# A change to a kernel

A Trainium2 kernel in Tile. Each change is traced through the code before it is run; then its result is given, and at the end why.

## The inputs

From the reference program:

~~~python
D_MODEL = 2048
BATCH = 1
SEQ = 512
DEPTH = 2
MIX_WIDTH = 2048
CONV_WIDTH = 1024
CONV_KERNEL = 31
MOBA_HEADS = 8
MOBA_HEAD_DIM = 128
MOBA_WIDTH = MOBA_HEADS * MOBA_HEAD_DIM
MOBA_BLOCK = 256
MOBA_TOPK = 3
MOBA_QCHUNK = 32
EVEN_IN = 3 * CONV_WIDTH + 4 * MOBA_WIDTH
DSA_HEADS = 16
DSA_HEAD_DIM = 128
DSA_WIDTH = DSA_HEADS * DSA_HEAD_DIM
Q_LORA = 512
KV_LORA = 256
IDX_HEADS = 16
IDX_DIM = 64
DSA_TOPK_MAX = 256
DSA_QCHUNK = 128
ODD_IN = Q_LORA + KV_LORA + IDX_DIM + IDX_HEADS + DSA_WIDTH
N_EVEN = (DEPTH + 1) // 2
N_ODD = DEPTH // 2
EPS = 1e-6
kernel_name = 'hybrid_conformer_moba_dsa_block'
_drawn_inputs = setup_inputs
def setup_inputs(seed: int = 0) -> dict:
    key = jax.random.key(seed)
    ks = jax.random.split(key, 24)
    f32 = jnp.float32
    out_mult = (2.0 * DEPTH) ** -0.5
    def w(k, shape, fan_in, mult=1.0):
        return jax.random.normal(k, shape, f32) * (mult * fan_in ** -0.5)
    def gain(k, shape):
        return 1.0 + 0.02 * jax.random.normal(k, shape, f32)
    def bias(k, shape):
        return 0.02 * jax.random.normal(k, shape, f32)
    return {
        'x': jax.random.normal(ks[0], (BATCH, SEQ, D_MODEL), f32),
        'even_norm': gain(ks[1], (N_EVEN, D_MODEL)),
        'even_w_in': w(ks[2], (N_EVEN, D_MODEL, EVEN_IN), D_MODEL),
        'even_b_glu': bias(ks[3], (N_EVEN, 2 * CONV_WIDTH)),
        'even_w_dw': w(ks[4], (N_EVEN, CONV_KERNEL, CONV_WIDTH), CONV_KERNEL),
        'even_b_dw': bias(ks[5], (N_EVEN, CONV_WIDTH)),
        'even_conv_ln_g': gain(ks[6], (N_EVEN, CONV_WIDTH)),
        'even_conv_ln_b': bias(ks[7], (N_EVEN, CONV_WIDTH)),
        'even_w_pw': w(ks[8], (N_EVEN, CONV_WIDTH, CONV_WIDTH), CONV_WIDTH),
        'even_b_pw': bias(ks[9], (N_EVEN, CONV_WIDTH)),
        'even_w_out': w(ks[10], (N_EVEN, MIX_WIDTH, D_MODEL), MIX_WIDTH, out_mult),
        'odd_norm': gain(ks[11], (N_ODD, D_MODEL)),
        'odd_w_in': w(ks[12], (N_ODD, D_MODEL, ODD_IN), D_MODEL),
        'odd_q_norm': gain(ks[13], (N_ODD, Q_LORA)),
        'odd_w_qb': w(ks[14], (N_ODD, Q_LORA, DSA_WIDTH), Q_LORA),
        'odd_kv_norm': gain(ks[15], (N_ODD, KV_LORA)),
        'odd_w_uk': w(ks[16], (N_ODD, DSA_HEADS, DSA_HEAD_DIM, KV_LORA), DSA_HEAD_DIM),
        'odd_w_uv': w(ks[17], (N_ODD, DSA_HEADS, KV_LORA, DSA_HEAD_DIM), KV_LORA),
        'odd_w_iq': w(ks[18], (N_ODD, Q_LORA, IDX_HEADS * IDX_DIM), Q_LORA),
        'odd_ik_ln_g': gain(ks[19], (N_ODD, IDX_DIM)),
        'odd_ik_ln_b': bias(ks[20], (N_ODD, IDX_DIM)),
        'odd_w_out': w(ks[21], (N_ODD, DSA_WIDTH, D_MODEL), DSA_WIDTH, out_mult),
        'final_norm': gain(ks[22], (D_MODEL,)),
    }
def setup_inputs(seed=0):
    import zlib
    import numpy as np
    out = dict(_drawn_inputs(seed))
    spreads = {}
    factors = {'even_norm': 8.0,
     'even_b_glu': 8.0,
     'even_b_dw': 8.0,
     'even_conv_ln_g': 8.0,
     'even_conv_ln_b': 8.0,
     'even_b_pw': 8.0,
     'odd_norm': 6.607,
     'odd_q_norm': 8.0,
     'odd_kv_norm': 8.0,
     'odd_ik_ln_g': 8.0,
     'odd_ik_ln_b': 8.0,
     'final_norm': 2.824}
    for name, (base, spread) in spreads.items():
        noise = np.random.default_rng([zlib.crc32(name.encode()), seed]).standard_normal(out[name].shape)
        drawn = base * np.exp(spread * noise) if base else spread * noise
        out[name] = jnp.asarray(drawn.astype(out[name].dtype))
    for name, factor in factors.items():
        out[name] = (out[name] * factor).astype(out[name].dtype)
    return out
~~~

## The kernel

This version passes the check below.

~~~python
from contextlib import ExitStack
import concourse.bass as bass
import concourse.tile as tile
from concourse import mybir
F32 = mybir.dt.float32
F32R = mybir.dt.float32r
I32 = mybir.dt.int32
AF = mybir.ActivationFunctionType
OP = mybir.AluOpType
PSUM = bass.MemoryType.PSUM
DRAM = bass.MemoryType.DRAM
P = 128
T = 512
NT = T // P
DM = 2048
KC = DM // P
CW = 1024
NCW = CW // P
TAPS = 31
HE = 8
HO = 16
HI = 16
DI = 64
KTOP = 128
TKP = 4.0
GI = 4
PIECE = 512
EPS = 1e-6
SCALE = 128.0 ** -0.5
IWS = 1.0 / 32.0
BIG = 3.0e38
OUT = -3.4e38
CUT = -3.3e38
def f32(ap):
    return ap.bitcast(F32)
class Builder:
    def __init__(self, tc, ctx, d, out):
        self.tc = tc
        self.nc = tc.nc
        self.d = d
        self.out = out
        self.t = 30.0
        p = lambda name, **k: ctx.enter_context(tc.tile_pool(name=name, bufs=1, **k))
        self.sb = p("sb")
        self.ps = p("ps", space=PSUM)
        self.dr = p("dr", space=DRAM)
        self.n = 0
        self.marks = []
    def at(self, t):
        self.tc.cur_priority = int(1000 * max(t, 1.0))
    def name(self, s):
        self.n += 1
        return f"{s}_{self.n}"
    BUFS = dict(A1=16, A2=16, G=8, Y=16, T=8, C=8, tmp=4, p=2, wr=4, wh=3, wl=3, u=4, pt=8, row=2, col=24, m8=6)
    def s(self, tag, shape=(P, T), dt=F32):
        return self.sb.tile(list(shape), dt, tag=tag, name=self.name(tag), bufs=self.BUFS[tag])
    PB = dict(g=2, s=2, x=3, o=1)
    def psum(self, tag):
        return self.ps.tile([P, 512], F32, tag="ps" + tag, name=self.name("ps" + tag), bufs=self.PB[tag])
    def const(self, name, shape, dt=F32):
        return self.sb.tile(list(shape), dt, tag="k_" + name, name=name, bufs=1)
    def mm3(self, ps, lh, ll, rh, rl, start, stop, first=False):
        mm = self.nc.tensor.matmul
        if first:
            mm(ps, lh, rh, start=start, stop=False)
            mm(ps, lh, rl, start=False, stop=False)
            return mm(ps, ll, rh, start=False, stop=stop)
        i = mm(ps, lh, rl, start=start, stop=False)
        mm(ps, ll, rh, start=False, stop=False)
        mm(ps, lh, rh, start=False, stop=stop)
        return i
    def split(self, src, th, tl, scale=None):
        nc = self.nc
        if scale is None:
            i = nc.scalar.activation(th, src, AF.Copy)
            nc.vector.tensor_tensor(tl, src, f32(th), op=OP.subtract)
        else:
            i = nc.scalar.activation(th, src, AF.Copy, scale=scale)
            nc.vector.scalar_tensor_tensor(tl, src, scale, f32(th), op0=OP.mult, op1=OP.subtract)
        return getattr(i, "ins", i)
    LEAD = 8.0
    def weights(self, dram, t, tags=("wr", "wh", "wl"), queue=None):
        n = dram.shape[-1]
        self.at(t - self.LEAD)
        raw = self.s(tags[0], (P, PIECE))
        wh = self.s(tags[1], (P, PIECE), F32R)
        wl = self.s(tags[2], (P, PIECE), F32R)
        (queue or self.nc.sync).dma_start(raw[:, :n], dram)
        self.split(raw[:, :n], wh[:, :n], wl[:, :n])
        return wh, wl
    STEP = 0.65
    def gemm(self, dram, xs, m=P, tag="g", n=T):
        nk = len(xs)
        ps = self.psum(tag)
        t0 = self.t
        per = PIECE // P
        cuts = list(range(0, nk, per)) + [nk]
        for k0, k1 in zip(cuts, cuts[1:]):
            nkk = k1 - k0
            wh, wl = self.weights(dram[:, k0 * m:(k0 + nkk) * m], t0 + self.STEP * k0)
            for k in range(nkk):
                self.at(t0 + self.STEP * (k0 + k))
                xh, xl = xs[k0 + k]
                i = self.mm3(ps[:m, :n], wh[:, k * m:(k + 1) * m], wl[:, k * m:(k + 1) * m], xh, xl,
                         k0 + k == 0, k0 + k == nk - 1)
                if k0 + k == 0:
                    self.marks.append((i.ins.name, t0))
        self.t = t0 + self.STEP * nk
        self.at(self.t)
        return ps
    XSTEP = 2.0
    def gemm_three(self, drams):
        ps = [self.psum(t) for t in "gsx"]
        t0 = self.t
        cuts = (0, 1, 2, 4, 8, 12, 16)
        for k0, k1 in zip(cuts, cuts[1:]):
            w = [self.weights(dram[:, k0 * P:k1 * P], t0 + self.XSTEP * k0 if k0 else 9.5, ("C", "T", "pt"),
                              self.nc.scalar if k0 == 0 and i else None) for i, dram in enumerate(drams)]
            for k in range(k0, k1):
                self.at(t0 + self.XSTEP * k)
                xh, xl = self.xs[k]
                for i, (wh, wl) in enumerate(w):
                    ws = slice((k - k0) * P, (k - k0 + 1) * P)
                    self.mm3(ps[i], wh[:, ws], wl[:, ws], xh, xl, k == 0, k == KC - 1, first=k < 2)
        self.t = t0 + 33
        return ps
    def colsum(self, src, rows=P, m=P, at=lambda o: None, tag="u"):
        sh, sl = self.s(tag, dt=F32R)[:rows], self.s(tag, dt=F32R)[:rows]
        self.split(src[:rows], sh, sl)
        at(2)
        ps = self.psum("o")
        for i, a in enumerate((sl, sh)):
            self.nc.tensor.matmul(ps[:m, :], self.one[:rows, :m], a, start=i == 0, stop=i == 1)
        return ps[:m, :]
    def rms(self, dst, sq, n, rows=P, t=None, gap=1.0):
        nc = self.nc
        at = (lambda o: None) if t is None else (lambda o: self.at(t + gap * o))
        at(0)
        ps = self.colsum(sq, rows, rows, at)
        at(4)
        v, y = self.s("u")[:rows, :T], self.s("u")[:rows, :T]
        dst = dst[:rows]
        nc.vector.tensor_scalar(v, ps, 1.0 / n, EPS, op0=OP.mult, op1=OP.add)
        nc.scalar.activation(y, v, AF.Abs_reciprocal_sqrt)
        nc.vector.tensor_tensor(dst, y, y, op=OP.mult)
        nc.vector.scalar_tensor_tensor(dst, dst, -0.5, v, op0=OP.mult, op1=OP.mult)
        nc.vector.scalar_tensor_tensor(dst, dst, 1.5, y, op0=OP.add, op1=OP.mult)
        return None if t is None else t + 11
    def inv_rms(self, dst, sq, n, rows=P, t=None, cs=range(NT), gap=1.0, col=None):
        nc = self.nc
        at = (lambda o: None) if t is None else (lambda o: self.at(t + gap * o))
        at(0)
        sq = sq if isinstance(sq, list) else [sq]
        m = len(cs)
        ps = self.psum("o")
        for i, c in enumerate(cs):
            for j, a in enumerate(sq):
                nc.tensor.matmul(ps[:, i:i + 1], a[:rows, c * P:(c + 1) * P], self.ones[:rows, 0:1],
                                 start=j == 0, stop=j == len(sq) - 1)
        at(2)
        v, y = [self.s("m8", (P, 8))[:, :m] for _ in range(2)]
        r = self.s("m8", (P, 8))[:, :m] if col is None else col
        nc.vector.tensor_scalar(v, ps[:, :m], 1.0 / n, EPS, op0=OP.mult, op1=OP.add)
        nc.scalar.activation(y, v, AF.Sqrt)
        nc.vector.reciprocal(y, y)
        nc.vector.tensor_tensor(r, y, y, op=OP.mult)
        nc.vector.scalar_tensor_tensor(r, r, -0.5, v, op0=OP.mult, op1=OP.mult)
        nc.vector.scalar_tensor_tensor(r, r, 1.5, y, op0=OP.add, op1=OP.mult)
        dg = self.s("u")
        at(6)
        for i in range(m):
            nc.vector.tensor_scalar(dg[:, i * P:(i + 1) * P], self.ident, r[:, i:i + 1], None, op0=OP.mult)
        at(9)
        ps = self.psum("o")
        nc.tensor.matmul(ps[:, :m * P], self.ones, dg[:, :m * P], start=True, stop=True)
        if dst is None:
            return ps
        nc.scalar.activation(dst, ps, AF.Copy)
        return None if t is None else t + 11
    def attention(self, q, k, v, bias, ts, tt, tv, ptag="p"):
        nc = self.nc
        px = []
        for c in range(NT):
            w = P * (c + 1)
            self.at(ts(c))
            ps = self.psum("s")
            cs = slice(c * P, (c + 1) * P)
            self.mm3(ps[:, :w], q[0][:, cs], q[1][:, cs], k[0][:, :w], k[1][:, :w], True, True)
            p = self.s(ptag)
            mn, sm = self.s("col", (P, 1)), self.s("col", (P, 1))
            nc.vector.tensor_tensor_reduce(out=p[:, :w], in0=ps[:, :w], in1=bias(c), scale=1.0, scalar=-OUT,
                                           op0=OP.add, op1=OP.min, accum_out=mn)
            nc.scalar.activation(p[:, :w], p[:, :w], AF.Exp, bias=mn, scale=-1.0, accum_out=sm)
            nc.vector.reciprocal(sm, sm)
            nc.vector.tensor_scalar(p[:, :w], p[:, :w], sm, None, op0=OP.mult)
            self.at(tt(c))
            if c == 0:
                px = [self.psum("x") for _ in range(3)]
            for j in range(c + 1):
                b, o = BLOCK[j]
                o += (c - j) * P
                nc.tensor.transpose(px[b][:, o:o + P], p[:, j * P:(j + 1) * P], self.ident)
        parts = []
        for b in (0, 1):
            ph, pl = self.s("pt", dt=F32R), self.s("pt", dt=F32R)
            self.split(px[b], ph, pl)
            parts.append((ph, pl))
        hl = self.s("pt", dt=F32R)
        self.split(px[2][:, :256], hl[:, :256], hl[:, 256:])
        parts.append((hl[:, :256], hl[:, 256:]))
        self.at(tv)
        po = self.psum("o")
        for j in range(NT):
            b, o = BLOCK[j]
            vh, vl = v(j)
            n = T - j * P
            self.mm3(po[:, j * P:], vh, vl, parts[b][0][:, o:o + n], parts[b][1][:, o:o + n], j == 0, j == NT - 1)
        return po
    def setup(self):
        nc, d = self.nc, self.d
        self.at(0)
        idle = self.s("u", dt=F32R)
        nc.vector.memset(f32(idle), 0.0)
        warm = self.s("m8", (P, 8))
        nc.scalar.activation(warm, f32(idle[:, :8]), AF.Copy)
        ps = self.psum("o")
        for i in range(7):
            nc.tensor.matmul(ps, idle[:, :P], idle, start=True, stop=True)
        jp = self.s("tmp", (P, P), I32)
        nc.gpsimd.iota(jp, pattern=[[1, P]], base=0, channel_multiplier=-1)
        self.ident = self.const("ident", (P, P))
        nc.vector.tensor_scalar(self.ident, jp, 0.0, None, op0=OP.is_equal)
        self.cmask = self.const("cmask", (P, T))
        nc.vector.memset(self.cmask, 0.0)
        nc.vector.tensor_scalar(self.cmask[:, T - P:], jp, 0.0, BIG, op0=OP.is_gt, op1=OP.mult)
        self.ones = self.const("ones", (P, P))
        nc.vector.memset(self.ones, 1.0)
        self.one = self.const("one", (P, P), F32R)
        nc.scalar.activation(self.one, self.ones, AF.Copy)
        self.zero_pad = None
        self.cst = self.const("cst", (P, d["cst"].shape[-1]))
        self.xg = self.const("xg", (P, KC))
        self.at(0.5)
        nc.scalar.dma_start(self.xg, d["xg"])
        self.at(30)
        nc.sync.dma_start(self.cst, d["cst"])
        self.r = self.const("r", (P, T))
        self.rcol = self.const("rcol", (P, NT))
    def c(self, key, i=0, rows=P):
        o = COLS[key] + i
        return self.cst[:rows, o:o + 1]
    def load_x(self):
        nc, d = self.nc, self.d
        self.xs = []
        raw = []
        acc = self.s("row")
        for k in range(KC):
            self.at(12 + self.XSTEP * k if k else 1)
            x = self.s("Y")
            nc.sync.dma_start(x, d["xT"][:, k, :])
            tag = "A1" if k < 8 else "A2"
            xh, xl = self.s(tag, dt=F32R), self.s(tag, dt=F32R)
            last = self.split(x, xh, xl, self.xg[:, k:k + 1])
            self.xs.append((xh, xl))
            raw.append(x)
        with self.tc.issue_after(last):
            for k in range(KC):
                self.at(40 + 0.6 * k)
                sq = acc if k == 0 else self.s("tmp")
                nc.scalar.activation(sq, raw[k], AF.Square)
                if k:
                    nc.vector.tensor_tensor(acc, acc, sq, op=OP.add)
        self.inv_rms(self.r, acc, DM, t=54, col=self.rcol)
        self.at(self.t)
    def conv_in(self):
        nc, d = self.nc, self.d
        self.cy, self.ag = [], []
        self.t = 20.0
        for n in range(NCW):
            if n == 0:
                pg, pv, pa = self.gemm_three([d["w_in"][m * NCW] for m in (1, 0, 2)])
                self.at(self.t)
            else:
                pg = self.gemm(d["w_in"][NCW + n], self.xs, tag="x" if n == 1 else "g")
            sg = self.s("tmp")
            nc.vector.tensor_tensor(sg, pg, self.r, op=OP.mult)
            nc.scalar.activation(sg, sg, AF.Sigmoid, bias=self.c("b_glu", NCW + n))
            if n:
                pv = self.gemm(d["w_in"][n], self.xs, tag="x" if n == 1 else "g")
            va = self.s("tmp")
            nc.vector.tensor_tensor(va, pv, self.r, op=OP.mult)
            u = self.s("u", (P, TAPS - 1 + T))
            nc.vector.memset(u[:, :TAPS - 1], 0.0)
            nc.vector.scalar_tensor_tensor(u[:, TAPS - 1:], va, self.c("b_glu", n), sg, op0=OP.add, op1=OP.mult)
            if n:
                pa = self.gemm(d["w_in"][2 * NCW + n], self.xs)
            g = self.s("G")
            nc.vector.tensor_tensor(g, pa, self.r, op=OP.mult)
            nc.scalar.activation(g, g, AF.Silu)
            keep = self.dr.tile([P, T], F32, tag=f"ag_{n}", name=f"ag_{n}", bufs=1)
            nc.sync.dma_start(keep, g)
            self.ag.append(keep)
            y = self.s("C")
            for i in range(TAPS):
                self.at(self.t + 10 + 1.6 * i)
                if i == 0:
                    nc.vector.tensor_scalar(y, u[:, :T], self.c("w_dw", n * TAPS), self.c("b_dw", n),
                                            op0=OP.mult, op1=OP.add)
                else:
                    nc.vector.scalar_tensor_tensor(y, u[:, i:i + T], self.c("w_dw", n * TAPS + i), y,
                                                   op0=OP.mult, op1=OP.add)
            self.cy.append(y)
    def conv_norm(self):
        nc = self.nc
        def step():
            nonlocal t
            t += 1.6
            self.at(t)
        t = self.t
        acc = self.s("row")
        for n in range(1, NCW):
            step()
            nc.vector.tensor_tensor(acc, self.cy[0] if n == 1 else acc, self.cy[n], op=OP.add)
        mu = self.s("row")
        t += 2
        self.at(t)
        nc.scalar.activation(mu, self.colsum(acc), AF.Copy, scale=1.0 / CW)
        yield
        t = self.t
        for n in range(NCW):
            step()
            nc.vector.tensor_tensor(self.cy[n], self.cy[n], mu, op=OP.subtract)
        acc = self.s("row")
        for n in range(NCW):
            self.at(t - 8 + n)
            sq = self.s("u") if n else acc
            nc.scalar.activation(sq, self.cy[n], AF.Square)
            if n:
                step()
                nc.vector.tensor_tensor(acc, acc, sq, op=OP.add)
        rs = self.s("row")
        self.rms(rs, acc, CW, t=t)
        yield
        t = self.t
        for n in range(NCW):
            step()
            nc.vector.tensor_tensor(self.cy[n], self.cy[n], rs, op=OP.mult)
        for n in range(NCW):
            self.at(t + 0.1 * n + n // 4 * 8)
            nc.scalar.activation(self.cy[n], self.cy[n], AF.Silu, scale=self.c("ln_g", n), bias=self.c("ln_b", n))
        yield
    def values(self, g, tags=("gg", "xx")):
        out = []
        for b in range(2):
            t0 = self.t
            ps = [self.psum(tag) for tag in tags[b]]
            for k in range(KC):
                wh, wl = self.weights(self.d["w_v"][g, k], t0 + 1.3 * k)
                self.at(t0 + 1.3 * k)
                xh, xl = self.xs[k]
                for i in range(2):
                    cs = slice((2 * b + i) * P, (2 * b + i + 1) * P)
                    self.mm3(ps[i], xh[:, cs], xl[:, cs], wh, wl, k == 0, k == KC - 1)
            self.t = t0 + 1.3 * KC
            self.at(self.t)
            for i in range(2):
                j = 2 * b + i
                vh, vl = self.s("G", dt=F32R), self.s("G", dt=F32R)
                self.split(ps[i], vh, vl, self.rcol[:, j:j + 1])
                out.append((vh, vl))
        return out
    def heads_qk(self, h):
        nc, parts = self.nc, []
        for w in range(2):
            ps = self.gemm(self.d["w_in"][(3 + w) * NCW + h], self.xs)
            z = self.s("tmp")
            if w == 0:
                nc.vector.scalar_tensor_tensor(z, ps, -SCALE, self.r, op0=OP.mult, op1=OP.mult)
            else:
                nc.vector.tensor_tensor(z, ps, self.r, op=OP.mult)
            zh, zl = self.s("T", dt=F32R), self.s("T", dt=F32R)
            self.split(z, zh, zl)
            parts.append((zh, zl))
        return parts
    def even(self):
        nc, d = self.nc, self.d
        self.conv_in()
        self.ys = [None] * KC
        qk = [self.heads_qk(h) for h in range(2)]
        for h in range(HE):
            if h > 1:
                qk.append(self.heads_qk(h))
            if h % 4 == 0:
                v = self.values(h // 4)
            th = self.t - 20.8
            q, k = qk[h]
            hs = slice(h % 4 * P, (h % 4 + 1) * P)
            po = self.attention(q, k, lambda j: (v[j][0][:, hs], v[j][1][:, hs]),
                                lambda c: self.cmask[:, T - P * (c + 1):],
                                lambda c: th + 23 + 1.3 * c, lambda c: th + 32 + 1.3 * c, th + 42)
            ps = self.gemm(d["w_in"][5 * NCW + h], self.xs)
            g = self.s("T")
            nc.vector.tensor_tensor(g, ps, self.r, op=OP.mult)
            nc.scalar.activation(g, g, AF.Silu)
            y = self.s("tmp")
            nc.vector.tensor_tensor(y, po, g, op=OP.mult)
            yh, yl = self.s("Y", dt=F32R), self.s("Y", dt=F32R)
            self.split(y, yh, yl)
            self.ys[NCW + h] = (yh, yl)
            self.t += 5.3
            if h == 1:
                norm = self.conv_norm()
            if 1 <= h <= 3:
                next(norm)
                self.at(self.t)
        self.at(self.t - 13)
        cs = []
        for n in range(NCW):
            ch, cl = self.s("A1" if n < 4 else "A2", dt=F32R), self.s("A1" if n < 4 else "A2", dt=F32R)
            self.split(self.cy[n], ch, cl)
            cs.append((ch, cl))
        for n in range(NCW):
            self.at(self.t - 10)
            y = self.s("u")
            nc.sync.dma_start(y, self.ag[n])
            ps = self.gemm(d["w_pw"][n], cs)
            nc.vector.scalar_tensor_tensor(y, ps, self.c("b_pw", n), y, op0=OP.add, op1=OP.mult)
            yh, yl = self.s("G", dt=F32R), self.s("T", dt=F32R)
            self.split(y, yh, yl)
            self.ys[n] = (yh, yl)
        ys = self.ys[NCW:] + self.ys[:NCW]
        self.x1 = []
        self.xs = []
        acc = self.s("row")
        for n in range(KC):
            self.at(self.t - 10)
            x = self.s("tmp")
            nc.sync.dma_start(x, d["xT"][:, n, :])
            ps = self.gemm(d["w_out"][n], ys)
            nc.vector.tensor_tensor(x, x, ps, op=OP.add)
            tag = "A1" if n < 8 else "A2"
            xh, xl = self.s(tag, dt=F32R), self.s(tag, dt=F32R)
            self.split(x, xh, xl, self.c("odd_norm", n))
            self.xs.append((xh, xl))
            keep = self.dr.tile([P, T], F32, tag=f"x1_{n}", name=f"x1_{n}", bufs=1)
            nc.sync.dma_start(keep, x)
            self.x1.append(keep)
            if n == 0:
                nc.scalar.activation(acc, x, AF.Square)
            else:
                sq = self.s("u")
                nc.scalar.activation(sq, x, AF.Square)
                nc.vector.tensor_tensor(acc, acc, sq, op=OP.add)
        self.rms(self.r, acc, DM)
    def normed(self, zs, n, key, tag):
        nc = self.nc
        acc = self.s("row")
        for i, z in enumerate(zs):
            if i == 0:
                nc.scalar.activation(acc, z, AF.Square)
            else:
                sq = self.s("u")
                nc.scalar.activation(sq, z, AF.Square)
                nc.vector.tensor_tensor(acc, acc, sq, op=OP.add)
        rs = self.s("row")
        self.rms(rs, acc, n)
        parts = []
        for i, z in enumerate(zs):
            nc.vector.scalar_tensor_tensor(z, z, self.c(key, i), rs, op0=OP.mult, op1=OP.mult)
            zh, zl = self.s(tag, dt=F32R), self.s(tag, dt=F32R)
            self.split(z, zh, zl)
            parts.append((zh, zl))
        return parts
    def scaled(self, n, tag):
        ps = self.gemm(self.d["w_in2"][n], self.xs)
        z = self.s(tag)
        self.nc.vector.tensor_tensor(z, ps, self.r, op=OP.mult)
        return z
    def odd(self):
        nc, d = self.nc, self.d
        cq = self.normed([self.scaled(n, "C") for n in range(4)], 512, "q_norm", "G")
        ckv = self.normed([self.scaled(4 + n, "C") for n in range(2)], 256, "kv_norm", "T")
        m = DI + HI
        ps = self.gemm(d["w_ikw"], self.xs, m=m)
        z = self.s("C")
        nc.vector.tensor_tensor(z[:m, :], ps[:m, :], self.r[:m, :], op=OP.mult)
        iw = self.const("iw", (P, NT, HI))
        px = self.psum("x")
        for c in range(NT):
            nc.tensor.transpose(px[:, c * P:c * P + m], z[:m, c * P:(c + 1) * P], self.ident[:m, :m])
            nc.vector.tensor_scalar(iw[:, c, :], px[:, c * P + DI:c * P + m], IWS, None, op0=OP.mult)
        ik = self.s("C")
        mu = self.colsum(z[:DI, :], DI, DI)
        nc.vector.scalar_tensor_tensor(ik[:DI, :], mu, -1.0 / DI, z[:DI, :], op0=OP.mult, op1=OP.add)
        sq = self.s("u")
        nc.scalar.activation(sq[:DI, :], ik[:DI, :], AF.Square)
        rs = self.s("row")
        self.rms(rs, sq, DI, DI)
        nc.vector.scalar_tensor_tensor(ik[:DI, :], ik[:DI, :], self.c("ik_g", 0, DI), rs[:DI, :],
                                       op0=OP.mult, op1=OP.mult)
        nc.vector.tensor_scalar(ik[:DI, :], ik[:DI, :], self.c("ik_b", 0, DI), None, op0=OP.add)
        nc.sync.dma_start(ik[DI:, :], ik[:DI, :])
        lo, hi = slice(0, DI), slice(DI, P)
        ilh, ihl = self.s("T", dt=F32R), self.s("T", dt=F32R)
        nc.scalar.activation(ihl[lo, :], ik[lo, :], AF.Copy)
        nc.scalar.activation(ilh[hi, :], ik[hi, :], AF.Copy)
        nc.vector.tensor_tensor(ilh[lo, :], ik[lo, :], f32(ihl[lo, :]), op=OP.subtract)
        nc.vector.tensor_tensor(ihl[hi, :], ik[hi, :], f32(ilh[hi, :]), op=OP.subtract)
        h0, zh = self.s("T", dt=F32R), self.s("T", dt=F32R)
        nc.vector.memset(f32(h0[hi, :]), 0.0)
        nc.vector.memset(f32(zh[lo, :]), 0.0)
        nc.scalar.activation(h0[lo, :], ik[lo, :], AF.Copy)
        nc.scalar.activation(zh[hi, :], ik[hi, :], AF.Copy)
        gates = []
        def gate():
            n = len(gates)
            ps = self.gemm(d["w_in2"][6 + n], self.xs)
            g = self.s("Y")
            nc.vector.tensor_tensor(g, ps, self.r, op=OP.mult)
            nc.scalar.activation(g, g, AF.Silu)
            gates.append(g)
        for _ in range(3):
            gate()
        sc = {c: self.s("C") for c in range(1, NT)}
        for i in range(HI // 2):
            ps = self.gemm(d["w_iq"][i], [(a[:, KTOP:], b[:, KTOP:]) for a, b in cq], n=T - KTOP)
            for e in range(2):
                h = 2 * i + e
                own, other = (lo, hi) if e == 0 else (hi, lo)
                iq = self.s("C", dt=F32R)
                n = T - KTOP
                nc.scalar.activation(iq[own, :n], ps[own, :n], AF.Copy)
                nc.vector.tensor_tensor(iq[other, :n], ps[own, :n], f32(iq[own, :n]), op=OP.subtract)
                cross, main = (ilh, h0) if e == 0 else (ihl, zh)
                for c in range(1, NT):
                    w = P * (c + 1)
                    cs = slice(c * P - KTOP, (c + 1) * P - KTOP)
                    px = self.psum("s" if (3 * h + c) % 5 < 2 else "x")
                    nc.tensor.matmul(px[:, :w], iq[:, cs], cross[:, :w], start=True, stop=False)
                    nc.tensor.matmul(px[:, :w], iq[:, cs], main[:, :w], start=False, stop=True)
                    rl = self.s("tmp" if (3 * h + c) % 2 else "u")
                    nc.scalar.activation(rl[:, :w], px[:, :w], AF.Relu)
                    if h == 0:
                        nc.vector.tensor_scalar(sc[c][:, :w], rl[:, :w], iw[:, c, h:h + 1], None, op0=OP.mult)
                    else:
                        nc.vector.scalar_tensor_tensor(sc[c][:, :w], rl[:, :w], iw[:, c, h:h + 1], sc[c][:, :w],
                                                       op0=OP.mult, op1=OP.add)
            self.t += 2
            if i < GI:
                gate()
        tk = self.t + 2
        for c in range(1, NT):
            self.at(tk)
            a = sc[c][:, :P * (c + 1)]
            nc.vector.tensor_tensor(a, a, self.cmask[:, T - P * (c + 1):], op=OP.subtract)
        for r in range(KTOP // 8):
            self.at(tk)
            tk += TKP
            m8 = [self.s("m8", (P, 8)) for _ in range(1, NT)]
            for c in range(1, NT):
                nc.vector.max(m8[c - 1], sc[c][:, :P * (c + 1)])
            for c in range(1, NT):
                a = sc[c][:, :P * (c + 1)]
                nc.vector.match_replace(out=a, in_to_replace=m8[c - 1], in_values=a, imm_value=OUT)
        for c in range(1, NT):
            a = sc[c][:, :P * (c + 1)]
            nc.vector.tensor_scalar(a, a, CUT, BIG, op0=OP.is_gt, op1=OP.mult)
        while len(gates) < HO:
            gate()
        def bias(c):
            return self.cmask[:, T - P:] if c == 0 else sc[c][:, :P * (c + 1)]
        self.ys = []
        D = 9.9
        for pair in range(HO // 2):
            t0 = self.t
            wv, wk, wq0, wq1 = [self.weights(d["w_qk"][pair, :, 512 * i:512 * (i + 1)], t0 + (0, 2.6, 3.9, 12.5)[i])
                                for i in range(4)]
            self.at(t0)
            v = []
            for b in range(2):
                ps = self.psum("g")
                for a in range(2):
                    c = 2 * b + a
                    for k in range(2):
                        cs = slice(c * P, (c + 1) * P)
                        ws = slice(256 * k, 256 * (k + 1))
                        self.mm3(ps[:, 256 * a:256 * (a + 1)], ckv[k][0][:, cs], ckv[k][1][:, cs],
                                 wv[0][:, ws], wv[1][:, ws], k == 0, k == 1)
                vh, vl = self.s("A2", dt=F32R), self.s("A2", dt=F32R)
                self.split(ps, vh, vl)
                v.append((vh, vl))
            for e in range(2):
                h = 2 * pair + e
                th = t0 + D * e + (0 if e else 2.6)
                parts = []
                for i, (w, xs, o) in enumerate(((wk, ckv, 256 * e), ((wq0, wq1)[e], cq, 0))):
                    self.at(th + 1.3 * i)
                    ps = self.psum("g")
                    for k in range(len(xs)):
                        ws = slice(o + P * k, o + P * (k + 1))
                        self.mm3(ps, w[0][:, ws], w[1][:, ws], xs[k][0], xs[k][1], k == 0, k == len(xs) - 1)
                    zh, zl = self.s("A2", dt=F32R), self.s("A2", dt=F32R)
                    if i:
                        nc.scalar.activation(zh, ps, AF.Copy, scale=-SCALE)
                        nc.vector.scalar_tensor_tensor(zl, ps, -SCALE, f32(zh), op0=OP.mult, op1=OP.subtract)
                    else:
                        self.split(ps, zh, zl)
                    parts.append((zh, zl))
                k, q = parts
                def vj(j):
                    o = 256 * (j % 2) + P * e
                    return v[j // 2][0][:, o:o + P], v[j // 2][1][:, o:o + P]
                po = self.attention(q, k, vj, bias, lambda c: th + 6.5 + 1.2 * c, lambda c: th + 12 + 1.2 * c, th + 19, "C")
                y = self.s("tmp")
                nc.vector.tensor_tensor(y, po, gates[h], op=OP.mult)
                yh, yl = self.s("Y", dt=F32R), self.s("A1", dt=F32R)
                self.split(y, yh, yl)
                self.ys.append((yh, yl))
            self.t = t0 + 2 * D
    def final(self):
        nc, d = self.nc, self.d
        late = 3
        x2, x1 = [], []
        acc = self.s("row")
        lasts = []
        def take(n, x, ps, hs):
            nc.vector.tensor_tensor(x[:, hs], x[:, hs], ps, op=OP.add)
            sq = self.s("u") if n else acc
            nc.scalar.activation(sq[:, hs], x[:, hs], AF.Square)
            if n == KC - 1:
                lasts.append(sq)
            elif n:
                nc.vector.tensor_tensor(acc[:, hs], acc[:, hs], sq[:, hs], op=OP.add)
            nc.scalar.activation(x2[n][:, hs], x[:, hs], AF.Copy, scale=self.c("final_norm", n))
        for n in range(KC):
            self.at(self.t - 10)
            x = self.s("tmp")
            nc.sync.dma_start(x, self.x1[n])
            x1.append(x)
            x2.append(self.s("G" if n < 8 else "C"))
            if n < KC - late:
                take(n, x, self.gemm(d["w_out2"][n], self.ys), slice(0, T))
        ws = []
        for i in range(late):
            for k0 in range(0, KC, PIECE // P):
                n = KC - late + i
                ws.append(self.weights(d["w_out2"][n, :, k0 * P:k0 * P + PIECE],
                                       self.t + 5.2 * i + 0.325 * k0, ("wr",) + (("A2", "A2") if i < 2 else ("T", "T"))))
        warm = self.s("m8", (P, 8))
        nc.scalar.activation(warm, acc[:, :8], AF.Sqrt)
        H = T // 2
        for half in range(2):
            hs = slice(half * H, (half + 1) * H)
            for i in range(late):
                n = KC - late + i
                ps = self.psum("g")
                for k in range(KC):
                    self.at(self.t + 0.325 * k)
                    wh, wl = ws[i * 4 + k // 4]
                    o = slice(k % 4 * P, (k % 4 + 1) * P)
                    yh, yl = self.ys[k]
                    self.mm3(ps[:, :H], wh[:, o], wl[:, o], yh[:, hs], yl[:, hs], k == 0, k == KC - 1)
                self.t += 5.2
                self.at(self.t)
                take(n, x1[n], ps[:, :H], hs)
            r = self.inv_rms(None, [acc, lasts[half]], DM, t=None if half else self.t + 2, gap=0.5,
                             cs=range(half * NT // 2, (half + 1) * NT // 2))
            for n in range(0, KC, 2):
                o = self.s(("wr", "wh", "wl")[n // 2 % 3], (P, PIECE))
                for i in range(2):
                    nc.vector.tensor_tensor(o[:, i * H:(i + 1) * H], x2[n + i][:, hs], r[:, :H], op=OP.mult)
                nc.sync.dma_start(self.out[:, n:n + 2, hs], o.rearrange("p (n t) -> p n t", t=H))
BLOCK = ((0, 0), (1, 0), (2, 0), (1, 384))
COLS = {}
TCKW = dict(schedule_with_timeline_sim=True)
def _columns():
    o = 0
    for key, n in (("b_glu", 2 * NCW), ("b_dw", NCW), ("w_dw", NCW * TAPS), ("ln_g", NCW),
                   ("ln_b", NCW), ("b_pw", NCW), ("odd_norm", KC), ("q_norm", 4), ("kv_norm", 2),
                   ("final_norm", KC), ("ik_g", 1), ("ik_b", 1)):
        COLS[key] = o
        o += n
    return o
NCOLS = _columns()
def body(tc, d, out):
    with ExitStack() as ctx:
        b = Builder(tc, ctx, d, out)
        b.setup()
        b.load_x()
        b.even()
        b.odd()
        b.final()
    return b
def layout(inputs):
    import numpy as np
    I = {k: np.asarray(v) for k, v in inputs.items()}
    cont = np.ascontiguousarray
    def tiles(w):
        k, n = w.shape
        return cont(w.reshape(k // P, P, n // P, P).transpose(2, 1, 0, 3)).reshape(n // P, P, k)
    a = {}
    a["xT"] = cont(I["x"][0].T.reshape(KC, P, T).transpose(1, 0, 2))
    wi = I["even_w_in"][0]
    a["w_in"] = tiles(np.concatenate([wi[:, :5 * CW], wi[:, 6 * CW:]], axis=1))
    a["w_v"] = cont(wi[:, 5 * CW:6 * CW].reshape(KC, P, 2, PIECE).transpose(2, 0, 1, 3))
    a["w_pw"] = tiles(I["even_w_pw"][0])
    wo = I["even_w_out"][0]
    a["w_out"] = tiles(np.concatenate([wo[CW:], wo[:CW]], axis=0))
    w2 = I["odd_w_in"][0]
    a["w_in2"] = tiles(np.concatenate([w2[:, :768], w2[:, 848:]], axis=1))
    a["w_ikw"] = cont(w2[:, 768:848].reshape(KC, P, 80).transpose(1, 0, 2)).reshape(P, KC * 80)
    a["w_iq"] = tiles(I["odd_w_iq"][0])
    qb = tiles(I["odd_w_qb"][0]).reshape(HO // 2, 2, P, 512).transpose(0, 2, 1, 3).reshape(HO // 2, P, 1024)
    uk = I["odd_w_uk"][0].reshape(HO // 2, 2, P, 2, P).transpose(0, 4, 1, 3, 2).reshape(HO // 2, P, 512)
    uv = I["odd_w_uv"][0].reshape(HO // 2, 2, 2, P, P).transpose(0, 3, 2, 1, 4).reshape(HO // 2, P, 512)
    a["w_qk"] = cont(np.concatenate([uv, uk, qb], axis=2))
    a["w_out2"] = tiles(I["odd_w_out"][0])
    col = lambda v: v.reshape(-1, P).T
    a["xg"] = cont(col(I["even_norm"][0]))
    pad = lambda v: np.concatenate([v, v]).reshape(P, 1)
    a["cst"] = cont(np.concatenate([
        col(I["even_b_glu"][0]), col(I["even_b_dw"][0]),
        I["even_w_dw"][0].reshape(TAPS, NCW, P).transpose(2, 1, 0).reshape(P, NCW * TAPS),
        col(I["even_conv_ln_g"][0]), col(I["even_conv_ln_b"][0]), col(I["even_b_pw"][0]), col(I["odd_norm"][0]),
        col(I["odd_q_norm"][0]), col(I["odd_kv_norm"][0]), col(I["final_norm"]),
        pad(I["odd_ik_ln_g"][0]), pad(I["odd_ik_ln_b"][0])], axis=1))
    return a
def kernel(**inputs):
    import numpy as np
    import concourse.bacc as bacc
    from concourse.bass_utils import run_bass_kernel_spmd
    arrays = {f"in_{k}": v for k, v in layout(inputs).items()}
    nc = bacc.Bacc("TRN2", target_bir_lowering=False, num_devices=1, dynamic_dma_scratch_size=8192)
    d = {k[3:]: nc.dram_tensor(k, v.shape, mybir.dt.from_np(v.dtype), kind="ExternalInput").ap()
         for k, v in arrays.items()}
    out = nc.dram_tensor("outT", (P, KC, T), F32, kind="ExternalOutput").ap()
    with tile.TileContext(nc, **TCKW) as tc:
        body(tc, d, out)
    r = run_bass_kernel_spmd(nc, [arrays], core_ids=[0])
    o = r.results[0]["outT"]
    return np.ascontiguousarray(o.transpose(2, 1, 0)).reshape(1, T, DM)
~~~

## The check

Each version is built for the chip and then run in the instruction-level simulator with its race detector on. The run must end, and the outputs must be finite and agree with the reference within bounds. A version can fail by a data race, a semaphore race, a deadlock, NaN or inf, wrong values, a read of memory that it has not written, or a refusal by the build. The simulator fills memory that was never written with NaN and refuses most reads of bytes that still belong to an earlier tile. Tile gives a tile its slot at its first write; tiles of one tag take their slots in the order in which the code first writes them, while other ready work may be reordered; a deadlock over slots is found when the kernel is built.

## Change 1, to the kernel above

~~~diff
--- before.py
+++ after.py
@@ -28,6 +28,7 @@
 EPS = 1e-6
 SCALE = 128.0 ** -0.5
 IWS = 1.0 / 32.0
+TURNED = range(2, 7)
 BIG = 3.0e38
 OUT = -3.4e38
 CUT = -3.3e38
@@ -51,7 +52,7 @@
     def name(self, s):
         self.n += 1
         return f"{s}_{self.n}"
-    BUFS = dict(A1=16, A2=16, G=8, Y=16, T=8, C=8, tmp=4, p=2, wr=4, wh=3, wl=3, u=4, pt=8, row=2, col=24, m8=6)
+    BUFS = dict(A1=16, A2=16, G=8, Y=16, T=8, C=8, tmp=4, wr=4, wh=3, wl=3, u=4, pt=7, row=2, col=24, m8=6)
     def s(self, tag, shape=(P, T), dt=F32):
         return self.sb.tile(list(shape), dt, tag=tag, name=self.name(tag), bufs=self.BUFS[tag])
     PB = dict(g=2, s=2, x=3, o=1)
@@ -103,6 +104,8 @@
                 xh, xl = xs[k0 + k]
                 i = self.mm3(ps[:m, :n], wh[:, k * m:(k + 1) * m], wl[:, k * m:(k + 1) * m], xh, xl,
                          k0 + k == 0, k0 + k == nk - 1)
+                if k0 + k == 6:
+                    self.mid = i.ins.name
                 if k0 + k == 0:
                     self.marks.append((i.ins.name, t0))
         self.t = t0 + self.STEP * nk
@@ -177,7 +180,7 @@
             return ps
         nc.scalar.activation(dst, ps, AF.Copy)
         return None if t is None else t + 11
-    def attention(self, q, k, v, bias, ts, tt, tv, ptag="p"):
+    def attention(self, q, k, v, bias, ts, tt, tv, ptag="u"):
         nc = self.nc
         px = []
         for c in range(NT):
@@ -216,6 +219,46 @@
             n = T - j * P
             self.mm3(po[:, j * P:], vh, vl, parts[b][0][:, o:o + n], parts[b][1][:, o:o + n], j == 0, j == NT - 1)
         return po
+    def turned(self, q, k, bias, ts):
+        nc = self.nc
+        z, y = self.turn
+        for c in range(NT):
+            w = P * (c + 1)
+            self.at(ts(c))
+            ps = self.psum("s")
+            cs = slice(c * P, (c + 1) * P)
+            self.mm3(ps[:, :w], q[0][:, cs], q[1][:, cs], k[0][:, :w], k[1][:, :w], True, True)
+            p = self.s("u")
+            mn, sm = self.s("col", (P, 1)), self.s("col", (P, 1))
+            nc.vector.tensor_tensor_reduce(out=p[:, :w], in0=ps[:, :w], in1=bias(c), scale=1.0, scalar=-OUT,
+                                           op0=OP.add, op1=OP.min, accum_out=mn)
+            nc.scalar.activation(p[:, :w], p[:, :w], AF.Exp, bias=mn, scale=-1.0, accum_out=sm)
+            nc.vector.reciprocal(sm, sm)
+            nc.vector.tensor_scalar(p[:, :w], p[:, :w], sm, None, op0=OP.mult)
+            nc.vector.transpose(z[:, :, c, :c + 1, :], p[:, :w].rearrange("p (j b x) -> p b j x", b=4, x=32))
+        for a in range(4):
+            for b in range(4):
+                nc.gpsimd.dma_start(y[32 * b:32 * (b + 1), a], z[32 * a:32 * (a + 1), b])
+    def turned_values(self, v, tv, behind):
+        y = self.turn[1]
+        self.at(tv - 2)
+        tiles = [self.s("pt", dt=F32R) for _ in range(5)]
+        parts = [(tiles[0], tiles[1]), (tiles[2], tiles[3]), (tiles[4][:, :256], tiles[4][:, 256:])]
+        for j in range(NT):
+            b, o = BLOCK[j]
+            n = T - j * P
+            src = y[:, :, j:, j, :].rearrange("p a c i -> p c a i")
+            i = self.split(src, *[x[:, o:o + n].rearrange("p (c a i) -> p c a i", a=4, i=32) for x in parts[b]])
+            if j == 0:
+                self.tc.add_manual_dep(i, behind, mybir.DependencyInfo(mybir.DependencyClass.Sync, mybir.DependencyReason.DATA))
+        self.at(tv)
+        po = self.psum("o")
+        for j in range(NT):
+            b, o = BLOCK[j]
+            vh, vl = v(j)
+            self.mm3(po[:, j * P:], vh, vl, parts[b][0][:, o:o + T - j * P], parts[b][1][:, o:o + T - j * P],
+                     j == 0, j == NT - 1)
+        return po
     def setup(self):
         nc, d = self.nc, self.d
         self.at(0)
@@ -245,6 +288,10 @@
         self.at(30)
         nc.sync.dma_start(self.cst, d["cst"])
         self.r = self.const("r", (P, T))
+        self.turn = [self.const("turn%d" % i, (P, 4 * T)).rearrange("p (b c j i) -> p b c j i", b=4, c=4, j=4)
+                     for i in range(2)]
+        self.at(60)
+        nc.vector.memset(self.turn[0], 0.0)
         self.rcol = self.const("rcol", (P, NT))
     def c(self, key, i=0, rows=P):
         o = COLS[key] + i
@@ -382,11 +429,18 @@
             self.split(z, zh, zl)
             parts.append((zh, zl))
         return parts
+    def gate(self, h, po, g):
+        y = self.s("tmp")
+        self.nc.vector.tensor_tensor(y, po, g, op=OP.mult)
+        yh, yl = self.s("Y", dt=F32R), self.s("Y", dt=F32R)
+        self.split(y, yh, yl)
+        self.ys[NCW + h] = (yh, yl)
     def even(self):
         nc, d = self.nc, self.d
         self.conv_in()
         self.ys = [None] * KC
         qk = [self.heads_qk(h) for h in range(2)]
+        late = None
         for h in range(HE):
             if h > 1:
                 qk.append(self.heads_qk(h))
@@ -394,19 +448,25 @@
                 v = self.values(h // 4)
             th = self.t - 20.8
             q, k = qk[h]
-            hs = slice(h % 4 * P, (h % 4 + 1) * P)
-            po = self.attention(q, k, lambda j: (v[j][0][:, hs], v[j][1][:, hs]),
-                                lambda c: self.cmask[:, T - P * (c + 1):],
-                                lambda c: th + 23 + 1.3 * c, lambda c: th + 32 + 1.3 * c, th + 42)
+            bias = lambda c: self.cmask[:, T - P * (c + 1):]
+            heads = lambda v, h: lambda j: [x[:, h % 4 * P:(h % 4 + 1) * P] for x in v[j]]
+            if h in TURNED:
+                self.turned(q, k, bias, lambda c: th + 23 + 1.3 * c)
+            else:
+                po = self.attention(q, k, heads(v, h), bias, lambda c: th + 23 + 1.3 * c,
+                                    lambda c: th + 32 + 1.3 * c, th + 42)
             ps = self.gemm(d["w_in"][5 * NCW + h], self.xs)
             g = self.s("T")
             nc.vector.tensor_tensor(g, ps, self.r, op=OP.mult)
             nc.scalar.activation(g, g, AF.Silu)
-            y = self.s("tmp")
-            nc.vector.tensor_tensor(y, po, g, op=OP.mult)
-            yh, yl = self.s("Y", dt=F32R), self.s("Y", dt=F32R)
-            self.split(y, yh, yl)
-            self.ys[NCW + h] = (yh, yl)
+            if h not in TURNED:
+                self.gate(h, po, g)
+            if late:
+                t = self.t
+                po0 = self.turned_values(late[0], t - 3, self.mid)
+                self.gate(h - 1, po0, late[1])
+                self.at(t)
+            late = (heads(v, h), g) if h in TURNED else None
             self.t += 5.3
             if h == 1:
                 norm = self.conv_norm()
@@ -730,7 +790,7 @@
     import concourse.bacc as bacc
     from concourse.bass_utils import run_bass_kernel_spmd
     arrays = {f"in_{k}": v for k, v in layout(inputs).items()}
-    nc = bacc.Bacc("TRN2", target_bir_lowering=False, num_devices=1, dynamic_dma_scratch_size=8192)
+    nc = bacc.Bacc("TRN2", target_bir_lowering=False, num_devices=1, dynamic_dma_scratch_size=1024)
     d = {k[3:]: nc.dram_tensor(k, v.shape, mybir.dt.from_np(v.dtype), kind="ExternalInput").ap()
          for k, v in arrays.items()}
     out = nc.dram_tensor("outT", (P, KC, T), F32, kind="ExternalOutput").ap()
~~~

### Trace

1. The hunks in order.
- `TURNED = range(2, 7)`: heads 2 to 6.
- `BUFS`: tag `p` removed, `pt` 8 to 7.
- `gemm`: `self.mid` names the first matmul of k = 6.
- `attention`: the default `ptag` becomes `u`.
- `turned`: softmax into `u`, DVE transpose into `z`, 16 GpSimd DMAs from `z` to `y`.
- `turned_values`: five `pt` tiles split from `y`, a manual edge, value matmuls in `pso`.
- `setup`: two const tiles (128, 2048) fp32, memset of `turn0`.
- `gate`: the old gating lines as a method.
- `even`: a turned head's values and gate move one trip later, through `late`.
- `dynamic_dma_scratch_size` 8192 to 1024.

2. Order of one trip h: `heads_qk(h)`, `values` if `h % 4 == 0`, `turned` or `attention`, gate gemm, `g`, then `if late:` `turned_values` for head h-1. `late` is set at the end of h = 2..6 and consumed in trips 3..7. `self.gate(h - 1, po0, late[1])` fills `ys[10..14]`. Heads 0, 1 and 7 fill `ys[8]`, `ys[9]`, `ys[15]`. No entry stays empty.

3. What does `y` hold when `turned_values` reads it? `self.turn` is one pair of tiles with `bufs=1`: `z, y = self.turn` in `turned` and `y = self.turn[1]` in `turned_values` name the same bytes for every head. The DMAs `y[32 * b:32 * (b + 1), a]` over a, b in 0..3 cover all of `y`. Traced order:
- h = 2: `turned(2)` writes `y`. `late` is None, so nothing reads it.
- h = 3: `turned(3)` overwrites `z` and all of `y`. Then `turned_values(late[0], ...)` reads `y` with the values of head 2.
- h = 5: `turned(5)` writes `y`, then the read for head 4.
- h = 6: `turned(6)` writes `y`, then the read for head 5.
- h = 7: not in `TURNED`, so `y` still holds head 6, and head 6 reads its own probabilities.

Tile derives read-after-write edges from traced order, so the split in trip 3 waits for the DMAs of head 3. `self.at(tv - 2)` sets a priority only. The manual edge makes the split later, never earlier. Heads 2, 3, 4 and 5 therefore combine the probabilities of head h+1 with their own values. All accesses are ordered and finite, and the result is wrong if the run gets that far.

4. Can the slots of tag `G` (8) let it get that far? In `conv_in` each `g` is released after its DMA to `keep`. `values(0)` at h = 0 takes 2 × 2 × 2 = 8 `G` tiles, which is every slot. Each tile is (128, 512) and serves heads 0 to 3 through `x[:, h % 4 * P:...]`. A tile is released only after all its readers. The last reader of these eight is now `turned_values` for head 3, whose `late[0] = heads(v, 3)` binds the group-0 list, traced at the end of trip 4.

At the start of trip 4, `values(1)` splits into eight new `G` tiles. Each first write needs a slot held by group 0. So `values(1)` splits wait for `turned_values(3)` matmuls.

5. What does `turned_values(3)` wait for? Its splits read `y`. By step 3 the latest writer is `turned(4)`, which needs `qk[4]`, traced before `values(1)`. Its PSUM tag is `s`, while `values` uses `"gg"` and `"xx"`. That chain alone does not pass through `values(1)`.

The manual edge does. `behind` is `self.mid`, set by the latest `gemm` that reached k = 6, which is `self.gemm(d["w_in"][5 * NCW + h], self.xs)` of trip 4 (nk = 16). That gemm takes `self.psum("g")`, and `PB` gives `g=2`.

6. Who holds the two `psg` slots? `values(1)` with b = 0 takes `[self.psum(tag) for tag in "gg"]`, both slots. Tiles of one tag are first written in code order, so both are written before the gate gemm's tile. They are released only after `self.split(ps[i], vh, vl, ...)` reads them, and that split writes `vh` of tag `G`. The chain:
- the split of `values(1)` b = 0 needs a `G` slot;
- a `G` slot frees when the matmuls of `turned_values(3)` have read group 0;
- the j = 0 matmuls read `tiles[0]`, written by the ScalarE copy `i`;
- `i` waits on `self.mid` of trip 4;
- that matmul writes a `psg` tile, whose slot frees only after the split in the first line.

7. Can any of the eight `G` tiles be released without `i`? The tiles of j = 1, 2, 3 are read by other matmuls, from parts with no manual edge. All of them write `po`: j = 0 writes `po[:, 0:]` with `start`, j = 1 writes `po[:, 128:]`, and so on. The regions overlap, so each later `mm3` is ordered behind j = 0, which needs `tiles[0]`. No group-0 tile loses its last reader before `i` runs. Do the `psg` slots free some other way? Both are read only by splits into `G`. The cycle holds on every schedule.

8. Does the old code differ here? There head 3 read group 0 inside trip 3, before `values(1)` was traced, so the slots freed with nothing later in the way. The deferral across the h = 3 to h = 4 boundary creates the cycle.

9. Tag `T` (8 slots). Trips 0 and 1 start with `qk[0]`, `qk[1]` holding 8. In trip 3, `g(2)` is live and `heads_qk(3)` adds 4; `turned(3)` releases those, and `g(3)` makes two live gates. The peak stays under 8 plus whatever `qk[2]` has not yet released, and its release depends on `turned(2)` alone.

10. Tag `pt` (7 slots). `gemm_three` takes `wl` from `pt`, three per cut, each freed by its own matmuls. `attention` takes 5; in trip 7 `turned_values(6)` takes 5 more after those are read. Tag `u` (4): `conv_norm` holds no `u` tile across a `yield`.

11. Space per partition. Added 2 × 8192 bytes; removed 2 × 2048 (`p`), 2048 (`pt`) and 7168 of scratch; net +3072. Totals: A1, A2, Y 98304; G, T, C 49152; tmp, wr, wh, wl, row 32768; pt 14336; u 4 × 2168 = 8672; turn 16384; ident, ones, one 1536; cmask, r 4096; `cst` 328 columns = 1312; xg, rcol, iw 336; col, m8 288. Sum 227184, plus 1024 is 228208, against 229376, before padding of the small tiles. The margin is about 1 KiB, so a refusal for space is possible but not shown.

12. Operands. The Trainium skill, "VectorE: DVE Perf Modes", states that the DVE transpose goes to SBUF in 32×32 blocks; both access patterns have an inner 32 and matching shapes (b, j, x). Whether the builder accepts the 4-dim form, the Trainium skill does not say. `turn0` is zeroed by the memset, so the unwritten blocks j > c copied by DMA are defined, and `y[:, :, j:, j, :]` reads only c ≥ j. Each DMA moves 32 runs of 2 KiB; whether 1024 bytes of scratch suffice is not stated.

13. Weighing. The slot cycle of steps 4 to 7 is certain and is found when the kernel is built, before any value is compared. The wrong probabilities of step 3 are also certain but come later. A refusal over space or the transpose operand is only possible. The forecast is a deadlock over `G` and `psg` slots in trip 4.

Verdict before the run: it deadlocks (chance of passing: 3 in 100).

### Result

The version deadlocked.

~~~text
DeadlockException: Deadlock detected!
Tile A1_1256_5907 (needed by I-5909, InstActivation from kernel.py::76) is waiting for a slot of tag 'A1' of pool 'sb' (bufs=16); all of that tag's slots are held by A1_10_104, A1_11_105, A1_13_110, A1_14_111, A1_16_116, A1_17_117, A1_19_122, A1_20_123, A1_22_128, A1_23_129, A1_25_134, A1_26_135, A1_28_140, A1_29_141, A1_7_98, A1_8_99.
Tile A2_1264_5923 (needed by I-5925, InstActivation from kernel.py::76) is waiting for a slot of tag 'A2' of pool 'sb' (bufs=16); all of that tag's slots are held by A2_31_146, A2_32_147, A2_34_152, A2_35_153, A2_37_158, A2_38_159, A2_40_164, A2_41_165, A2_43_170, A2_44_171, A2_46_176, A2_47_177, A2_49_182, A2_50_183, A2_52_188, A2_53_189.
Tile G_934_4512 (needed by I-4514, InstActivation from kernel.py::79) is waiting for a slot of tag 'G' of pool 'sb' (bufs=8); all of that tag's slots are held by G_558_2917, G_559_2918, G_560_2921, G_561_2922, G_612_3119, G_613_3120, G_614_3123, G_615_3124.
Tile psg_1008_4786 (needed by I-4793, InstMatmult from kernel.py::69) is waiting for a slot of tag 'psg' of pool 'ps' (bufs=2); all of that tag's slots are held by psg_884_4318, psg_885_4319.
Tile wh_1019_4842 (needed by I-4845, InstActivation from kernel.py::76) is waiting for a slot of tag 'wh' of pool 'sb' (bufs=3); all of that tag's slots are held by wh_1010_4788, wh_1013_4806, wh_1016_4824.
Tile wr_1041_4949 (needed by I-4952, InstDMACopy from kernel.py::89) is waiting for a slot of tag 'wr' of pool 'sb' (bufs=4); all of that tag's slots are held by wr_1018_4841, wr_1032_4895, wr_1035_4913, wr_1038_4931.
If the tiles on a line above must be live at the same time, raise bufs= for their tag or give some of them another tag.
  line 797, in kernel: with tile.TileContext(nc, **TCKW) as tc:
~~~

## Trying a fix

Steps 4 to 7 found the cycle: `G_934_4512` needs a group-0 `G` slot, while `psg_1008_4786`, trip 4's gate gemm, waits for `psg_884_4318` or `psg_885_4319` from `values(1)`. Step 3 adds overwritten `y`. The deferred read must precede both `values` and `turned`.

~~~diff
--- before.py
+++ after.py
@@ -445,4 +445,9 @@
             if h > 1:
                 qk.append(self.heads_qk(h))
+            if late:
+                t = self.t
+                po0 = self.turned_values(late[0], t - 3, self.mid)
+                self.gate(h - 1, po0, late[1])
+                self.at(t)
             if h % 4 == 0:
                 v = self.values(h // 4)
@@ -462,9 +467,4 @@
             if h not in TURNED:
                 self.gate(h, po, g)
-            if late:
-                t = self.t
-                po0 = self.turned_values(late[0], t - 3, self.mid)
-                self.gate(h - 1, po0, late[1])
-                self.at(t)
             late = (heads(v, h), g) if h in TURNED else None
             self.t += 5.3
~~~

`self.mid` now names a matmul of the key gemm in `heads_qk(h)`, and group 0 has its last reader before `values(1)`, so every slot owner and edge precedes its waiter. Head h-1 also reads `y` before `turned(h)` refills it. Five `pt` tiles and one `pso` fit, and no space is added. What could still fail is hidden behind the deadlock: the 1024-byte DMA scratch or the transpose pattern. Chance of passing: 84 in 100.

The patched version passed the check.

The run confirms that the patched version builds and agrees with the reference; it was not run on a chip. The patch cures the fault for the check and keeps `TURNED`, both buffers and the deferral. It gives up tying a deferred split to the gate gemm: the edge now names k = 6 of the key gemm. One move mends both the slot cycle and the overwrite of `y`, so neither was tested alone.

## Why change 1 failed

The rule comes from the message: a tile needs a free slot of its tag at its first write, so when all of that tag's slots are held, the last accesses of at least one holder must not depend on anything that waits, directly or through other slots and edges, for that write. Before the change, head 3 read its values inside trip 3, so group 0 had all its readers before `values(1)` was traced, and no manual edge pointed at a later gemm. Each head also used its own probabilities before the next head ran.

On a chip. The build stops while the instructions are being ordered, so no program exists and nothing reaches a chip.

The trace in hindsight. Steps 4 to 7 decided it. Step 11 is false in "`cst` 328 columns = 1312": the columns are 16 + 8 + 248 + 8 + 8 + 8 + 16 + 4 + 2 + 16 + 1 + 1 = 336, 1344 bytes, so the sums are 227216 and 228240. Step 9 overstates in "Trips 0 and 1 start with `qk[0]`, `qk[1]` holding 8": only trip 0 does, since `qk[0]` has its last readers in trip 0. Step 12 left open the 4-dim transpose and the 1024-byte scratch; the patched version keeps both, so build and simulator accept them. The wrong probabilities of step 3 follow from the code, but no run reached them.

To carry over. When a consumer is deferred to a later loop trip, list the pool tags it keeps alive and check whether a refill of a full tag is traced in between, following manual edges and PSUM slots back to that refill. Check also whether a single shared buffer is overwritten before the deferred read.
